# A change to a kernel

A Trainium2 kernel in Tile. Each change is traced through the code before it is run; then its result is given, and at the end why.

## The inputs

From the reference program:

~~~python
D_MODEL = 1024
BATCH = 1
SEQ = 512
DEPTH = 1
PLE_DIM = 256
EPS = 1e-6
SSD_HEADDIM = 64
SSD_INNER = D_MODEL
SSD_HEADS = SSD_INNER // SSD_HEADDIM
SSD_GROUPS = 2
SSD_STATE = 128
SSD_CONV = 4
SSD_CHUNK = 128
SSD_CONV_CH = SSD_INNER + 2 * SSD_GROUPS * SSD_STATE
CONF_CH = D_MODEL
CONF_KERNEL = 31
OFF_XBC = SSD_INNER
OFF_DT = OFF_XBC + SSD_CONV_CH
OFF_GLU = OFF_DT + SSD_HEADS
OFF_GATE = OFF_GLU + 2 * CONF_CH
N_IN = OFF_GATE + 2 * D_MODEL
N_GROUPS = 4
EXPERTS_PER_GROUP = 8
N_EXPERTS = N_GROUPS * EXPERTS_PER_GROUP
TOP_K = 2
D_EXPERT = 512
MOE_BLOCK = 256
kernel_name = 'hybrid_ssd_conformer_hmoe_block'
~~~

The reference program's inputs, by name, type and shape:

~~~text
x: float32 [1, 512, 1024]
p: float32 [1, 1, 512, 256]
norm_mix_g: float32 [1, 1024]
w_in: float32 [1, 1024, 6672]
ssd_conv_w: float32 [1, 4, 1536]
ssd_conv_b: float32 [1, 1536]
ssd_dt_bias: float32 [1, 16]
ssd_a_log: float32 [1, 16]
ssd_d: float32 [1, 16]
ssd_norm_g: float32 [1, 1024]
w_ssd_out: float32 [1, 1024, 1024]
conf_dw_w: float32 [1, 31, 1024]
conf_dw_b: float32 [1, 1024]
conf_ln_g: float32 [1, 1024]
conf_ln_b: float32 [1, 1024]
w_conf_out: float32 [1, 1024, 1024]
w_o: float32 [1, 1024, 1024]
norm_ffn_g: float32 [1, 1024]
router_group_w: float32 [1, 1024, 4]
router_group_b: float32 [1, 4]
router_expert_w: float32 [1, 1024, 32]
router_expert_b: float32 [1, 32]
expert_w_gate: float32 [1, 32, 1024, 512]
expert_w_up: float32 [1, 32, 1024, 512]
expert_w_down: float32 [1, 32, 512, 1024]
norm_ple_g: float32 [1, 1024]
w_ple_gate: float32 [1, 1024, 1024]
w_ple_proj: float32 [1, 256, 1024]
final_norm_g: float32 [1024]
~~~

## The kernel

This version passes the check below. Parts that the changes do not touch are left out, as marked.

~~~python
from collections import defaultdict
import math
from contextlib import ExitStack
import concourse.bass as bass
import concourse.tile as tile
from concourse import mybir
from concourse._compat import with_exitstack
F32 = mybir.dt.float32
F32R = mybir.dt.float32r
BF = mybir.dt.bfloat16
I32 = mybir.dt.int32
AF = mybir.ActivationFunctionType
OP = mybir.AluOpType
AX = mybir.AxisListType
D = 1024
T = 512
NT = T // 128
KD = D // 128
EPS = 1e-6
INNER = 1024
NH = 16
HD = 64
CONV_CH = 1536
OFF_XBC = INNER
OFF_DT = OFF_XBC + CONV_CH
OFF_GLU = OFF_DT + NH
OFF_GATE = OFF_GLU + 2 * D
NEXP = 32
NGRP = 4
PER = 8
DE = 512
SL = 64
ST = 32
QS = 4 * ST
PLE = 256
CK = 31
_CH = {}
# ... lines 38 to 42 left out
NCHAN = _o
NFIX = 4
PLAN = ["22 22", "22 211", "31 211", "22 211", "31 211", "22 211", "211"]
GROUPS = []
CAP = []
# ... lines 48 to 57 left out
RANK = [0] * NEXP
for _i, _b in enumerate(sorted(range(NEXP), key=lambda b: (b >= NFIX, -CAP[b], b))):
    RANK[_b] = _i
_CST = {}
PAGES = 11
BT = dict(room=8, raw=20, hi=1, page=1.27, mm=3.5, cap=5.0, sp=5, fill=[1.8, 0.9], late=[7, 2])
TUNE = dict(
# ... lines 65 to 76 left out
NCST = _o
class Parts:
    def __init__(self, tiles, n):
        self.tiles = tiles
        self.n = n
    def __getitem__(self, i):
        t = self.tiles[i[1] // self.n]
        return t[i[0], i[2]] if self.n == 1 else t[i[0], i[1] % self.n, i[2]]
class Timed:
    def __init__(self, eng, clock, cost):
        self.eng = eng
        self.clock = clock
        self.cost = cost
    def __getattr__(self, name):
        f = getattr(self.eng, name)
        def call(*a, **k):
            o = k["out"] if "out" in k else a[0] if a else None
            if o is not None and hasattr(o, "shape"):
                n = 1
                for v in o.shape[1:]:
                    n *= v
                self.clock[0] += self.cost(n, name)
            return f(*a, **k)
        return call
class Core:
    def __init__(self, nc):
        self.nc = nc
        self.pe = [0.0]
        self.dve = [0.0]
        self.vector = Timed(nc.vector, self.dve, lambda n, f: n / 960 + (0.13 if f == "scalar_tensor_tensor" else 0.07))
        self.tensor = Timed(nc.tensor, self.pe, lambda n, f: max(0.107, n / 2350))
    def __getattr__(self, name):
        return getattr(self.nc, name)
@with_exitstack
def tile_hybrid(ctx: ExitStack, tc: tile.TileContext, x, p, chan, rowv, rows, cst, w_in, w_ssd, w_conf, w_o,
                rw, eg, eu, ed, w_pg, w_pp, out, dbg=None):
    nc = Core(tc.nc)
    sb = ctx.enter_context(tc.tile_pool(name="sb", bufs=1))
    ps = ctx.enter_context(tc.tile_pool(name="ps", bufs=1, space=bass.MemoryType.PSUM))
    dr = ctx.enter_context(tc.tile_pool(name="dr", bufs=1, space=bass.MemoryType.DRAM))
    ctx.enter_context(tc.manual_schedule())
    def st(shape, dt, tag, bufs=1):
        return sb.tile(shape, dt, name=tag, tag=tag, bufs=bufs)
    def acc():
        return ps.tile([128, 512], F32, name="acc", tag="acc", bufs=6)
    def acc2():
        return ps.tile([128, 512], F32, name="acc2", tag="acc2", bufs=2)
    def mm(o, a, b, start, stop):
        nc.tensor.matmul(o, a, b, start=start, stop=stop)
        if b.dtype == F32:
            nc.pe[0] += max(0.1, 3 * o.shape[-1] / 2370)
    chv = st([128, NCHAN], F32, "chan")
    nc.gpsimd.dma_start(chv, chan)
    def ch(n, i, w=1):
        o = _CH[n][0]
        return chv[:, o + i:o + i + w]
    rwv = st([128, rowv.shape[1]], F32, "rowv")
    nc.gpsimd.dma_start(rwv, rowv.to_broadcast([128, rowv.shape[1]]))
    ident = st([128, 128], F32, "ident")
    nc.gpsimd.memset(ident, 0.0)
    nc.gpsimd.affine_select(out=ident, in_=ident, compare_op=OP.not_equal, fill=1.0, base=0,
                            pattern=[[-1, 128]], channel_multiplier=1)
    tri = st([128, 128], F32, "tri")
    nc.gpsimd.memset(tri, 1.0)
    nc.gpsimd.affine_select(out=tri, in_=tri, compare_op=OP.is_ge, fill=0.0, base=0,
                            pattern=[[1, 128]], channel_multiplier=-1)
    ones = st([128, 128], F32, "ones")
    nc.gpsimd.memset(ones, 1.0)
    identr = st([128, 128], F32R, "identr")
    nc.vector.tensor_copy(identr, ident)
    negm = st([128, 128], F32, "k2", 4)
    nc.gpsimd.memset(negm, 0.0)
    nc.gpsimd.affine_select(out=negm, in_=negm, compare_op=OP.is_ge, fill=-1e30, base=0,
                            pattern=[[1, 128]], channel_multiplier=-1)
    negr = st([128, 128], F32R, "negr")
    nc.vector.tensor_copy(negr, negm)
    def junk():
        return st([128, D], BF, "k2", 4)
    def mean_sq(ss, n, w):
        x = st([128, w], F32, "rsx", 2)
        nc.vector.tensor_scalar(x, ss, 1.0 / n, EPS, op0=OP.mult, op1=OP.add)
        return x
    def rstd_of(x, w):
        i = st([128, w], I32, "rsi")
        nc.vector.tensor_scalar(i, x.bitcast(I32), 1, None, op0=OP.logical_shift_right)
        nc.vector.tensor_scalar(i, i, -1.0, 1597463007.0, op0=OP.mult, op1=OP.add)
        nc.vector.tensor_scalar(x, x, -0.5, None, op0=OP.mult)
        r = st([128, w], F32, "rst", 3)
        y = i.bitcast(F32)
        t = st([128, w], F32, "rsx", 2)
        for _ in range(3):
            if w == 1:
                nc.vector.scalar_tensor_tensor(t, y, x, y, op0=OP.mult, op1=OP.mult)
            else:
                nc.vector.tensor_mul(t, y, y)
                nc.vector.tensor_mul(t, t, x)
            nc.vector.scalar_tensor_tensor(r, t, 1.5, y, op0=OP.add, op1=OP.mult)
            y = r
        return r
    def split_t(dsth, dstl, src, g):
        if g is not None:
            nc.scalar.activation(dsth, src, AF.Copy, scale=g)
            nc.vector.scalar_tensor_tensor(dstl, src, g, dsth, op0=OP.mult, op1=OP.subtract)
        else:
            nc.scalar.copy(dsth, src)
            nc.vector.tensor_sub(dstl, src, dsth)
    pend = {}
    def page(shape, dt, key):
        v = pend.pop(key, None)
        if v is None:
            v = st([128, 4 * T], dt, "w", PAGES)
            pend[key] = v[:, 2 * T:]
            v = v[:, :2 * T]
        return v.rearrange("p (a b) -> p a b", b=shape[2]) if len(shape) == 3 else v
    def pages(n, dt):
        k = object()
        return Parts([page([128, 2, T], dt, k) for _ in range(n)], 2)
    al = slice(None)
    LAG = TUNE["lag"]
    LEAD = TUNE["lead"]
    units = []
    loads = []
    jobs = defaultdict(list)
    state = {"pairs": 0, "n": 0, "load": 0, "room": 4, "split": 0, "lo": 0, "credit": 0, "top": 0}
    def load(src, wide):
        loads.append(dict(src=src, wide=wide))
        return loads[-1]
    def unit(src, mms, cost=0.0, plain=False):
        srcs = [] if src is None else src if isinstance(src, list) else [src]
        units.append(dict(lds=[load(s, plain) for s in srcs], mms=mms, cost=cost, plain=plain))
        return len(units) - 1
    def job(n, f, *a):
        jobs[n].append((f, a))
    tasks = []
    def task(early, late, cost, f, *a):
        tasks.append((early, late, cost, f, a))
    def pump():
        while state["load"] < len(loads):
# ... lines 215 to 218 left out
            if ld["wide"]:
                state["room"] -= 2
                ld["t"] = st([128] + list(src.shape[1:]), F32, "w", PAGES)
            else:
                state["room"] -= 1
                ld["t"] = page([128] + list(src.shape[1:]), F32, "raw")
            nc.sync.dma_start(ld["t"], src)
            state["load"] += 1
    def free(n):
        state["room"] += n
    def split_hi():
        n = state["split"]
        if n >= len(units):
            return False
        u = units[n]
        if u["lds"] and not u["plain"]:
            ld = u["lds"][0]
            if "t" not in ld:
                pump()
            if "t" not in ld:
                assert n >= NB
                return False
            u["raw"] = ld["t"]
            u["wh"], u["wl"] = [page(list(u["raw"].shape), F32R, n) for _ in range(2)]
            nc.scalar.copy(u["wh"], u["raw"])
        state["split"] += 1
        return True
    def split_lo():
        n = state["lo"]
        if n >= state["split"]:
            return
        state["lo"] += 1
        u = units[n]
        if u["lds"] and not u["plain"]:
            nc.vector.tensor_sub(u["wl"], u["raw"], u["wh"])
            free(1)
    def split():
        split_hi()
        split_lo()
    def issue(n):
        while jobs.get(n):
            f, a = jobs[n].pop(0)
            f(*a)
        balance()
    def mid():
        issue(state["n"] - 0.5)
    def fill_pe(n, room):
        while room > 0:
            t = min((t for t in tasks if t[0] <= n), key=lambda t: t[1], default=None)
            if t is None:
                return
            tasks.remove(t)
            state["credit"] -= t[2]
            room -= t[2]
            t[3](*t[4])
    def after(u):
# ... lines 275 to 278 left out
        state["credit"] = min(state["credit"] + BT["page"] * (2 if u["plain"] else 1) * len(u["lds"]) - u["cost"], BT["cap"])
        while True:
            t = min((t for t in tasks if t[0] <= n), key=lambda t: t[1], default=None)
            if t is None or (state["credit"] <= 0 and t[1] > n):
                break
            tasks.remove(t)
            state["credit"] -= t[2]
            t[3](*t[4])
    def step():
# ... lines 288 to 297 left out
        if u["plain"]:
            ws = [ld["t"] for ld in u["lds"]]
            u["mms"](ws)
            free(2 * len(ws))
        elif u["mms"] is not None:
            u["mms"](u["wh"], u["wl"])
        after(u)
    def run(upto=None):
        while state["n"] < (len(units) if upto is None else upto):
            step()
    def block(w, r0, nr, c0, ncol):
        return lambda: w[r0:r0 + nr, c0:c0 + ncol].rearrange("(k p) n -> p k n", p=128)
    P = {}
    def proj(key, w, c0, ah, alo):
        def mms(wh, wl):
            pt = acc()
            P[key] = pt
            for k in range(KD):
                if k == KD // 2:
                    mid()
                mm(pt, wh[:, k, :], ah[al, k, al], k == 0, False)
                mm(pt, wh[:, k, :], alo[al, k, al], False, False)
                mm(pt, wl[:, k, :], ah[al, k, al], False, k == KD - 1)
        return unit(block(w, 0, D, c0, 128), mms)
    def tokproj(key, w, ah, alo, n, done=None, pre=None):
        first = None
        for kb in range(4):
            def mms(wh, wl, kb=kb):
                if kb == 0:
                    P[key, n] = [acc() for _ in range(NT)]
                for c in range(NT):
                    cs = slice(c * 128, (c + 1) * 128)
                    for kk in range(2):
                        k = 2 * kb + kk
                        o = P[key, n][c]
                        mm(o, ah[al, k, cs], wh[:, kk, :], k == 0, False)
                        mm(o, ah[al, k, cs], wl[:, kk, :], False, False)
                        mm(o, alo[al, k, cs], wh[:, kk, :], False, k == KD - 1)
                    if kb == 3 and done is not None:
                        done(c)
            if kb == 3 and pre is not None:
                pre()
            i = unit(block(w, kb * 256, 256, n * 512, 512), mms)
            first = i if first is None else first
        return first
    xl, xn = [Parts([page([128, D], F32, "x") for _ in range(NT)], 1) for _ in range(2)]
    ss = st([128, NT], F32, "ss", 2)
    for c in range(NT):
        nc.sync.dma_start(xl[al, c, al], x[c * 128:(c + 1) * 128, :])
        nc.scalar.activation(junk(), xl[al, c, al], AF.Square, accum_out=ss[:, c:c + 1])
    uh = st([128, KD, T], F32R, "uh")
    ul = st([128, KD, T], F32R, "ul")
    def first_norm():
        pts = [acc() if k < 6 else acc2() for k in range(KD)]
        for c in (0, 1, 3, 2):
            if c in (0, 3):
                b = c // 2 * 2
                r = rstd_of(mean_sq(ss[:, b:b + 2], D, 2), 2)
            if c == 3:
                split_hi()
            if c == 2:
                nc.scalar.activation(xn[al, c, al], xl[al, c, al], AF.Copy, scale=r[:, 0:1])
            else:
                nc.vector.tensor_scalar(xn[al, c, al], xl[al, c, al], r[:, c % 2:c % 2 + 1], None, op0=OP.mult)
            for k in range(KD):
                nc.tensor.transpose(pts[k][:, c * 128:(c + 1) * 128], xn[al, c, slice(k * 128, (k + 1) * 128)], ident)
        split_lo()
        for k in range(KD):
            split_t(uh[:, k, :], ul[:, k, :], pts[k], ch("mix", k))
    cj = [None] * KD
    queues = []
    def fill(n):
        for i in range(n):
            if not queues:
                return
            q = queues[1 if i % 3 == 1 and len(queues) > 1 else 0]
            q.pop(0)()
            if not q:
                queues.remove(q)
    def balance():
        nc.dve[0] = max(nc.dve[0], nc.pe[0] - LAG)
        i = 0
        while queues and nc.dve[0] < nc.pe[0] + LEAD:
            q = queues[1 if i % 3 == 1 and len(queues) > 1 else 0]
            q.pop(0)()
            if not q:
                queues.remove(q)
            i += 1
    ln = {}
    def late():
        if "late" not in ln:
            t = pages(2, F32)
            ln["late"] = [t[al, i, al] for i in range(4)]
        return ln["late"]
    live = [0]
    def room_glu():
        while live[0] >= 3 and queues:
            fill(1)
        live[0] += 1
    def glu(j):
        nb = proj(("b", j), w_in, OFF_GLU + D + 128 * j, uh, ul)
        na = proj(("a", j), w_in, OFF_GLU + 128 * j, uh, ul)
        loc = {}
        def sig():
            g = st([128, CK - 1 + T], F32, "glu", 3)
            nc.gpsimd.memset(g[:, :CK - 1], 0.0)
            nc.scalar.activation(g[:, CK - 1:], P.pop(("b", j)), AF.Tanh, scale=0.5)
            loc["g"] = g
        def mul():
            g = loc["g"]
            nc.vector.scalar_tensor_tensor(g[:, CK - 1:], g[:, CK - 1:], 1.0, P.pop(("a", j)), op0=OP.add, op1=OP.mult)
            def first():
                c = st([128, T], F32, "cj", 9) if j < 6 else late()[j - 6]
                nc.scalar.activation(c, g[:, CK - 1:], AF.Identity, bias=ch("dwb", j),
                                     scale=ch("dww", CK * j + CK - 1))
                cj[j] = c
            def tap(i):
                c = cj[j]
                nc.vector.scalar_tensor_tensor(c, g[:, i:i + T], ch("dww", CK * j + i), c, op0=OP.mult, op1=OP.add)
                if i == CK - 2:
                    live[0] -= 1
                    if "sum" not in ln:
                        ln["sum"] = st([128, T], F32, "cj", 9)
                        nc.vector.tensor_copy(ln["sum"], c)
                    else:
                        nc.vector.tensor_add(ln["sum"], ln["sum"], c)
# ... lines 424 to 434 left out
    def xbc(j):
        n = proj(("x", j), w_in, OFF_XBC + 128 * j, uh, ul)
        loc = {}
        def head():
            a = st([128, T], F32, "k2", 4)
            nc.scalar.activation(a, P["x", j], AF.Identity, bias=ch("c4b", j), scale=ch("c4w", 4 * j + 3))
            loc["a"] = a
        def conv():
            pt = P.pop(("x", j))
            a = loc["a"]
            for i in range(3):
                s = 3 - i
                nc.vector.scalar_tensor_tensor(a[:, s:], pt[:, :T - s], ch("c4w", 4 * j + i), a[:, s:],
                                               op0=OP.mult, op1=OP.add)
                fill(1)
        def silu():
            a = loc["a"]
            loc["d"] = a if j < 8 else bt[:, j - 8, :] if j < 10 else ct[:, j - 10, :]
            nc.scalar.activation(loc["d"], a, AF.Silu)
        def trans():
            if not xs:
                xs.extend(pages(2, F32) for _ in range(2))
            tp = acc()
            for c in range(NT):
                nc.tensor.transpose(tp[:, c * 128:(c + 1) * 128], loc["d"][:, c * 128:(c + 1) * 128], ident)
            loc["t"] = tp
        def out_():
            v = loc["t"].rearrange("p (c n) -> p c n", n=128)
            if j < 8:
                for i, t in enumerate(xs[j // 4].tiles):
                    nc.scalar.copy(t[:, :, (j % 4) * 128:(j % 4 + 1) * 128], v[:, 2 * i:2 * i + 2, :])
            else:
                nc.scalar.copy(btok[:, :, j - 8, :], v)
        job(n + 1, head)
        job(n + 1, conv)
        job(n + 2, silu)
        if j < 10:
            job(n + 3, trans)
            job(n + 3, out_)
        return n
    z = st([128, NT, D], F32, "Z")
    def z_quarter(i):
        pt = [None, None]
        def mms(kb, wh, wl):
            if kb == 0:
                pt[:] = [acc(), acc()]
            for c in range(NT):
                if c == 2:
                    mid()
                cs = slice(c * 128, (c + 1) * 128)
                o = pt[c // 2][:, (c % 2) * 256:(c % 2 + 1) * 256]
                for kk in range(4):
                    k = 4 * kb + kk
                    mm(o, uh[al, k, cs], wh[:, kk, :], k == 0 and c % 2 == 0, False)
                    mm(o, uh[al, k, cs], wl[:, kk, :], False, False)
                    mm(o, ul[al, k, cs], wh[:, kk, :], False, k == KD - 1 and c % 2 == 1)
        def epi(b):
            nc.scalar.activation(z[:, 2 * b:2 * b + 2, i * 256:(i + 1) * 256],
                                 pt[b].rearrange("p (c n) -> p c n", n=256), AF.Silu)
        for kb in range(2):
            n = unit(block(w_in, kb * 512, 512, i * 256, 256), lambda wh, wl, kb=kb: mms(kb, wh, wl))
        for b in range(2):
            job(n + 1, epi, b)
    dtw = st([128, KD, 16], F32, "k2", 4)
    nc.gpsimd.dma_start(dtw, w_in[:, OFF_DT:OFF_DT + 16].rearrange("(k p) n -> p k n", p=128))
    S = {}
    W = [128, NT, 16]
    def sm(n, b=1):
        return st(W, F32, n, b)
    def dtw_split():
        dtp = st([128, KD, 2, 16], F32R, "m", 2)
        nc.scalar.copy(dtp[:, :, 0, :], dtw)
        nc.vector.tensor_sub(dtp[:, :, 1, :], dtw, dtp[:, :, 0, :])
        S["dtp"] = dtp
    def dt0():
        dtp = S.pop("dtp")
        pt = acc()
        for k in range(KD):
            w = dtp[:, k].rearrange("p a n -> p (a n)")
            mm(pt[:32], w, uh[:, k, :], k == 0, False)
            mm(pt[:32], w, ul[:, k, :], False, k == KD - 1)
        dh = st([32, T], F32, "hm")
        nc.scalar.copy(dh, pt[:32])
        sel2 = st([32, 16], F32, "sel2")
        nc.vector.tensor_add(sel2, ident[:32, :16], ident[:32, 16:32])
        S.update(dh=dh, sel2=sel2)
    def dt1():
        p2 = acc()
        for c in range(NT):
            mm(p2[:, c * 16:(c + 1) * 16], S["dh"][:, c * 128:(c + 1) * 128], S["sel2"], True, True)
        raw = sm("et")
        nc.vector.tensor_add(raw, p2[:, :64].rearrange("p (c n) -> p c n", n=16), rwv[:, None, 0:16].to_broadcast(W))
        e = sm("dtx", 4)
        nc.scalar.activation(e, raw, AF.Abs)
        nc.scalar.activation(e, e, AF.Exp, scale=-1.0)
        ea = st([128, 16], F32, "ea")
        nc.scalar.activation(ea, rwv[:, 16:32], AF.Exp)
        S.update(raw=raw, e=e, ea=ea)
    def dt2():
        raw, e = S["raw"], S["e"]
        q = sm("dtx", 4)
        nc.vector.tensor_scalar(q, e, 2.0, None, op0=OP.add)
        nc.vector.reciprocal(q, q)
        s = sm("dtx", 4)
        nc.vector.tensor_mul(s, e, q)
        s2 = sm("dtx", 4)
        nc.vector.tensor_mul(s2, s, s)
        a = sm("nac")
        nc.vector.tensor_scalar(a, s2, 1.0 / 17, 1.0 / 15, op0=OP.mult, op1=OP.add)
        for m in (13, 11, 9, 7, 5, 3, 1):
            nc.vector.tensor_mul(a, a, s2)
            nc.vector.tensor_scalar(a, a, 1.0 / m, None, op0=OP.add)
        nc.vector.tensor_mul(a, a, s)
        nc.vector.tensor_scalar(raw, raw, 0.0, None, op0=OP.max)
        dt = sm("dt")
# ... lines 550 to 559 left out
    def dt3():
        dta = S["dta"]
        fl = dta.rearrange("p c n -> p (c n)")
        pc = acc()
        mm(pc[:, :64], tri, fl, True, True)
        mm(pc[:, 64:128], ones, fl, True, True)
        ph = acc()
        for c in range(NT):
            mm(ph[:16, c * 128:(c + 1) * 128], dta[:, c, :], tri, True, True)
        S.update(pc=pc, ph=ph)
    def dt4():
# ... lines 571 to 592 left out
    def r3(v):
        return v.rearrange("p (h q) -> p h q", q=HD)
    B8 = [128, 8, HD]
    C = [dict() for _ in range(NT)]
    def ssd_cb(c):
        cs = slice(c * 128, (c + 1) * 128)
        pcb = acc()
        for g in range(2):
            mm(pcb[:, g * 128:(g + 1) * 128], bt[:, g, cs], ct[:, g, cs], True, True)
        cb = st([128, 2, 128], F32, "cb", 2)
        nc.scalar.copy(cb, pcb[:, :256].rearrange("p (g n) -> p g n", n=128))
        C[c]["cb"] = cb
    def ssd_decay(c, q):
        cs = slice(c * 128, (c + 1) * 128)
        pg = acc()
        mm(pg, identr, negr[:, None, :].to_broadcast([128, 4, 128]), True, False)
        for i in range(4):
            hh = 4 * q + i
# ... lines 611 to 617 left out
    def ssd_mix(c, q):
        m = C[c]["m", q]
        g = q // 2
        nc.vector.tensor_tensor(m, m, C[c]["cb"][:, g:g + 1, :].to_broadcast([128, 4, 128]), op=OP.mult)
    def ssd_diag(c, q):
        if q % 2 == 0:
            C[c]["py", q // 2] = acc2()
        for i in range(4):
            hh = 4 * q + i
            mm(C[c]["py", q // 2][:, (hh % 8) * 64:(hh % 8 + 1) * 64], C[c]["m", q][:, i, :],
               xs[hh // 8][al, c, slice((hh % 8) * 64, (hh % 8 + 1) * 64)], True, True)
    def ssd_skip(c):
        y = st([128, D], F32, "k4", 2)
        for g in range(2):
            gs = slice(g * 512, (g + 1) * 512)
            nc.vector.tensor_tensor(r3(y[:, gs]), r3(xs[g][al, c, al]),
                                    rwv[:, 32 + 8 * g:40 + 8 * g, None].to_broadcast(B8), op=OP.mult)
        C[c]["y"] = y
    def ssd_sum(c, g):
        gs = slice(g * 512, (g + 1) * 512)
        nc.vector.tensor_add(C[c]["y"][:, gs], C[c]["y"][:, gs], C[c].pop(("py", g)))
    def ssd_off(c, g):
        cs = slice(c * 128, (c + 1) * 128)
        po = acc()
        mm(po, ct[:, g, cs], prev[g], True, True)
        t = st([128, T], F32, "k2", 4)
        for i in range(8):
            nc.scalar.activation(t[:, i * HD:(i + 1) * HD], po[:, i * HD:(i + 1) * HD], AF.Copy,
                                 scale=S["et"][:, c, 8 * g + i:8 * g + i + 1])
        C[c]["off", g] = t
    def ssd_add(c, g):
        gs = slice(g * 512, (g + 1) * 512)
        nc.vector.tensor_add(C[c]["y"][:, gs], C[c]["y"][:, gs], C[c].pop(("off", g)))
    def ssd_state(c, g):
        xw = st([128, T], F32, "k2", 4)
        for i in range(8):
            nc.scalar.activation(xw[:, i * HD:(i + 1) * HD], xs[g][al, c, slice(i * HD, (i + 1) * HD)], AF.Copy,
                                 scale=S["wd"][:, c, 8 * g + i:8 * g + i + 1])
        C[c]["xw", g] = xw
    def ssd_carry(c, g):
        pst = acc()
        mm(pst, btok[:, c, g, :], C[c].pop(("xw", g)), True, True)
        if c == 0:
            prev[g] = st([128, T], F32, f"prev{g}")
            nc.scalar.copy(prev[g], pst)
        else:
            nw = prev[g]
            nc.vector.tensor_tensor(r3(nw), r3(nw), S["cd"][:, c, g * 8:(g + 1) * 8, None].to_broadcast(B8), op=OP.mult)
            nc.vector.tensor_add(nw, nw, pst)
    def ssd_gate(c):
        y = C[c]["y"]
        nc.vector.tensor_mul(y, y, z[:, c, :])
    def ssd_sq(c):
        s1 = st([128, 1], F32, "ss1", 2)
        nc.scalar.activation(junk(), C[c]["y"], AF.Square, accum_out=s1)
        C[c]["r"] = rstd_of(mean_sq(s1, INNER, 1), 1)
    def ssd_scale(c):
        nc.scalar.activation(C[c]["y"], C[c]["y"], AF.Copy, scale=C[c]["r"])
    def ssd_norm(c, k2):
# ... lines 677 to 681 left out
        pt = acc()
        for kk in range(4):
            k = 4 * k2 + kk
            nc.tensor.transpose(pt[:, kk * 128:(kk + 1) * 128], y[:, k * 128:(k + 1) * 128], ident)
        for kk in range(4):
            k = 4 * k2 + kk
            split_t(yhl["h"][al, k, cs], yhl["l"][al, k, cs], pt[:, kk * 128:(kk + 1) * 128], ch("ssdg", k))
    class Late:
        def __init__(self, key):
            self.key = key
        def __getitem__(self, i):
            return yhl[self.key][i]
# ... lines 694 to 711 left out
    def step_jobs(js):
        for o, f, a in sorted(js, key=lambda j: j[0]):
            job(o, f, *a)
    m1 = []
    def gate_sig1(j):
        if j < 2:
            m1.append(st([128, T], F32, "cj", 9))
        elif j == 2:
            t = pages(2, F32)
            m1.extend(t[al, i, al] for i in range(4))
        elif j == 6:
            m1.extend(late()[2:])
        nc.scalar.activation(m1[j], P.pop(("g", j)), AF.Tanh, scale=0.5)
    def gate_mul(j):
        nc.vector.scalar_tensor_tensor(m1[j], m1[j], 1.0, P.pop(("o", j)), op0=OP.add, op1=OP.mult)
    gc = {}
    def gate_sig2(j):
        if not gc:
            gc["t"] = st([128, KD, T], F32, "Z")
        nc.scalar.activation(gc["t"][:, j, :], P.pop(("g2", j)), AF.Tanh, scale=0.5)
    def gate_conv(j):
        n = proj(("g2", j), w_in, OFF_GATE + D + 128 * j, uh, ul)
        job(n + 1, gate_sig2, j)
    def gate_ssd(j):
        n = proj(("g", j), w_in, OFF_GATE + 128 * j, uh, ul)
        job(n + 1 if j < 2 else max(n + 1, XD + 0.5), gate_sig1, j)
    def ssd_out(j):
        n = proj(("o", j), w_ssd, 128 * j, Late("h"), Late("l"))
        job(n + 1, gate_mul, j)
        if j == KD - 1:
            job(n, free, 2)
    KIND = {"g": gate_ssd, "c": gate_conv, "u": glu, "o": ssd_out, "x": xbc, "z": z_quarter}
    seq = TUNE["seq"].split()
    at = {}
    n = 0
    for w in seq:
        at[w] = n
        n += {"z": 2, "u": 2}.get(w[0], 1) if w not in ("ssd", "ln") else 0
    f0, NLN = at["ssd"], at["ln"]
    ZD = max(at["z%d" % i] for i in range(4)) + 1
    def halve():
        nc.vector.tensor_scalar(ch("dww", 0, KD * CK), ch("dww", 0, KD * CK), 0.5, None, op0=OP.mult)
# ... lines 754 to 758 left out
    XD = math.ceil(max(j[0] for j in js if j[1] in (ssd_diag, ssd_skip)))
# ... lines 760 to 766 left out
    def ln0():
        while queues:
            fill(2)
        pm = acc()
        mm(pm, ones, ln["sum"], True, True)
        ln["pm"] = pm
    def ln1(j):
        nc.vector.scalar_tensor_tensor(cj[j], ln["pm"], -1.0 / D, cj[j], op0=OP.mult, op1=OP.add)
        t = ln["sum"] if j == 0 else st([128, T], F32, "k2", 4)
        nc.scalar.activation(t, cj[j], AF.Square)
        ln["sq", j] = t
    def ln_add(j):
        if j == 0:
            ln["pv"] = acc()
        t = ln.pop(("sq", j))
        for c in range(NT):
            mm(ln["pv"][:, c:c + 1], t[:, c * 128:(c + 1) * 128], ones[:, 0:1], j == 0 and c == 0,
               j == KD - 1 and c == NT - 1)
    def ln2():
        r = rstd_of(mean_sq(ln["pv"][:, :NT], D, NT), NT)
        t = st([128, NT, 128], F32, "hm")
        w = [128, NT, 128]
        nc.vector.tensor_tensor(t, ident[:, None, :].to_broadcast(w), r[:, :, None].to_broadcast(w), op=OP.mult)
        ln["rd"] = t
    def ln_rs():
        ln["rs"] = acc()
        mm(ln["rs"], ones, ln["rd"].rearrange("p c n -> p (c n)"), True, True)
    cm = {}
    def ln3(j):
# ... lines 796 to 809 left out
    def mix_out(j):
        if not mx:
            mx["h"] = st([128, KD, T], F32R, "uh")
            mx["l"] = st([128, KD, T], F32R, "ul")
        sg = gc["t"][:, j, :]
        nc.vector.scalar_tensor_tensor(sg, sg, 1.0, P.pop(("c", j)), op0=OP.add, op1=OP.mult)
        nc.vector.tensor_add(sg, sg, m1[j])
        split_t(mx["h"][al, j, al], mx["l"][al, j, al], sg, 0.5)
# ... lines 818 to 823 left out
        pt = []
# ... lines 825 to 847 left out
        def __init__(self, key):
            self.key = key
        def __getitem__(self, i):
            return mx[self.key][i]
    hh_ = {}
    def load_h():
        h = st([128, NT, D], F32, "Z")
        for c in range(NT):
            nc.sync.dma_start(h[:, c, :], x[c * 128:(c + 1) * 128, :])
        hh_["h"] = h
    pj = {}
    def p_load():
        pj["p"] = page([128, NT, PLE], F32, "p")
        nc.gpsimd.dma_start(pj["p"], p.rearrange("(c t) n -> t c n", t=128))
    def p_tr(k):
        pt = acc()
        for c in range(NT):
            nc.tensor.transpose(pt[:, c * 128:(c + 1) * 128], pj["p"][:, c, k * 128:(k + 1) * 128], ident)
        if k == 0:
            pj["h"], pj["l"] = [page([128, 2, T], F32R, "ph") for _ in range(2)]
        split_t(pj["h"][:, k, :], pj["l"][:, k, :], pt, None)
    def p_mm(c, wh, wl):
        pj["s"] = pt = acc()
        cs = slice(c * 128, (c + 1) * 128)
        for k in range(2):
            mm(pt, pj["h"][:, k, cs], wh[:, k, :], k == 0, False)
            mm(pt, pj["h"][:, k, cs], wl[:, k, :], False, False)
            mm(pt, pj["l"][:, k, cs], wh[:, k, :], False, k == 1)
    def p_out(n, c):
        if c % 2 == 0:
            pj["o", n, c // 2] = page([128, 2, T], F32, "po")
        nc.scalar.activation(pj["o", n, c // 2][:, c % 2, :], pj.pop("s"), AF.Copy, scale=0.5)
    NO = len(units)
# ... lines 881 to 883 left out
    NB = len(units)
    for i in range(4, 0, -1):
        job(NB - i, free, 2 if i > 1 else BT["raw"] - BT["room"] - 6)
    def add_h(c, n):
        hv = hh_["h"][:, c, n * 512:(n + 1) * 512]
        nc.vector.tensor_add(hv, hv, P["o2", n][c])
    R = {}
    def rout_load():
        gf = st([128, D], F32, "bt")
        nc.gpsimd.dma_start(gf, rows[0:1, :].to_broadcast([128, D]))
        rws = st([128, KD, 36], F32, "glu", 3)
        nc.gpsimd.dma_start(rws, rw.rearrange("(k p) n -> p k n", p=128))
        R.update(gf=gf, rws=rws)
    def rout_scale():
        rws = R["rws"]
        nc.vector.tensor_tensor(rws, rws, ch("ffng", 0, KD)[:, :, None].to_broadcast([128, KD, 36]), op=OP.mult)
        R["ss"] = st([128, NT, 2], F32, "ss", 2)
        R["pl"] = acc2()
    def rout_sq(c, n):
        hv = hh_["h"][:, c, n * 512:(n + 1) * 512]
        j = st([128, 512], BF, "k2", 4)
        nc.scalar.activation(j, hv, AF.Square, accum_out=R["ss"][:, c, n:n + 1])
    def rout_tr(c, n):
        hv = hh_["h"][:, c, n * 512:(n + 1) * 512]
        pt = acc()
        for k in range(4):
            nc.tensor.transpose(pt[:, k * 128:(k + 1) * 128], hv[:, k * 128:(k + 1) * 128], ident)
        t = st([128, 4, 128], F32, "k2", 4)
        nc.scalar.copy(t, pt.rearrange("p (k n) -> p k n", n=128))
        R["t", c, n] = t
    def rout_mm(c, n):
        t = R.pop(("t", c, n))
        for k in range(4):
            mm(R["pl"][:, c * 36:(c + 1) * 36], t[:, k, :], R["rws"][:, 4 * n + k, :],
               n == 0 and c == 0 and k == 0, n == 1 and c == NT - 1 and k == 3)
    def rout_ms():
        R["x"] = mean_sq(R["ss"][:, :, 0], D, NT)
    def rout_g(c, n):
        ns = slice(n * 512, (n + 1) * 512)
        t = st([128, 512], F32, "cj", 9)
        nc.vector.tensor_mul(t.rearrange("t (k p) -> t p k", k=KD),
                             hh_["h"][:, c, ns].rearrange("t (p k) -> t p k", k=KD),
                             R["gf"][:, ns].rearrange("t (p k) -> t p k", k=KD))
        R["g", c, n] = t
    def rout_tok(c):
        add_h(c, 1)
        rout_sq(c, 1)
        rout_g(c, 1)
        if c > 1:
            rout_mm(c - 2, 1)
        if c:
            rout_tr(c - 1, 1)
    def table(f):
        nc.scalar.activation(st([128, 1], F32, "ss1", 2), ones[:, 0:1], f)
    banks = []
    CS = {}
    def rout_small():
        for t in ("prev1", "hm", "prev0"):
            banks.append([st([128, 512], F32, t), 0])
        CS["t"] = small([128, NCST])
        nc.gpsimd.dma_start(CS["t"], cst)
        CS["zero"] = small([128, 1])
        for n, v in (("tri", tri), ("ones", ones)):
            CS[n] = st([128, 128], BF, "dtx", 4)
            nc.vector.tensor_copy(CS[n], v)
        nc.gpsimd.memset(CS["zero"], 0.0)
    def cs_(n):
        o, w = _CST[n]
        return CS["t"][:, o:o + w]
    def small(shape):
        n = 1
        for v in shape[1:]:
            n *= v
        b = next(b for b in banks if b[1] + n <= 512)
        v = b[0][:shape[0], b[1]:b[1] + n]
        b[1] += n
        if len(shape) == 3:
            v = v.rearrange("p (a b) -> p a b", b=shape[2])
        elif len(shape) == 4:
            v = v.rearrange("p (a b c) -> p a b c", b=shape[2], c=shape[3])
        return v
    job(NO, rout_load)
# ... lines 966 to 975 left out
    G = {}
    def weights(w, b):
        if b < NFIX:
            v = w[b]
        else:
            if b not in G:
                G[b] = nc.sync.value_load(R["eid"][0:1, b:b + 1], min_val=0, max_val=NEXP - 1)
            v = w[bass.ds(G[b], 1)].rearrange("o a n -> (o a) n")
        return v.rearrange("(p k) n -> p k n", p=128)
    XT = {}
    HT = {}
    PG = {}
    PY = {}
    GW = {gi: QS * len(g) for gi, g in enumerate(GROUPS)}
    def strips(o, a, ws, quad, start, stop):
        for (b, j0, ns), w in zip(quad, ws):
            for j in range(j0, j0 + ns):
                js = slice(j * ST, (j + 1) * ST)
                nc.tensor.matmul(o[js], a[:, js], w, start=start, stop=stop)
    def gu_unit(gi, q, i, kp):
        quad = GROUPS[gi][q]
        def mms(ws):
            if kp == 0:
                PG[gi, q, i] = acc()
            for kk in range(4):
                k = 4 * kp + kk
                strips(PG[gi, q, i], XT[gi, k // 2][:, k % 2, q * QS:(q + 1) * QS], [w[:, kk, :] for w in ws], quad,
                       k == 0, k == KD - 1)
        return unit([lambda b=m[0]: weights((eg, eu)[i], b)[:, 4 * kp:4 * kp + 4, :] for m in quad], mms, BT["mm"],
                    True)
    def d_unit(gi, q, fp):
        quad = GROUPS[gi][q]
        def mms(ws):
            if fp == 0:
                PY[gi, q] = [acc2(), acc2()]
            for f in (2 * fp, 2 * fp + 1):
                for n in range(2):
                    strips(PY[gi, q][n], HT[gi, q][:, f, :], [w[:, f % 2, n * 512:(n + 1) * 512] for w in ws], quad,
                           f == 0, f == 3)
        return unit([lambda b=m[0]: weights(ed, b)[:, 2 * fp:2 * fp + 2, :] for m in quad], mms, BT["mm"], True)
    def hid_act(gi, q):
        t = st([128, DE], F32, "k2", 4)
        nc.scalar.activation(t, PG.pop((gi, q, 0)), AF.Silu)
        HT[gi, q] = t
    def hid_mul(gi, q):
        t = st([128, DE], F32, "k2", 4)
        nc.vector.tensor_mul(t.rearrange("s (f p) -> s p f", f=4), HT[gi, q].rearrange("s (p f) -> s p f", f=4),
                             PG.pop((gi, q, 1)).rearrange("s (p f) -> s p f", f=4))
        HT[gi, q] = t
    def hid_tr(gi, q):
        pt = acc()
        for f in range(4):
            nc.tensor.transpose(pt[:, f * 128:(f + 1) * 128], HT[gi, q][:, f * 128:(f + 1) * 128], ident)
        t = st([128, 4, QS], F32, "m", 2)
        nc.scalar.copy(t, pt.rearrange("p (f s) -> p f s", s=QS))
        HT[gi, q] = t
    def one_hot(gi):
        if gi == 0:
            G["ohs"] = st([128, 2, NT, 2 * QS], F32R, "w", PAGES)
        return G["ohs"][:, gi % 2]
    def hot(gi, q):
        if q == 0:
            G["oh", gi] = one_hot(gi)
        for b, j0, ns in GROUPS[gi][q]:
            r = ns * ST
            o = q * QS + j0 * ST
            nc.vector.tensor_tensor(G["oh", gi][:, :, o:o + r], cs_("slot")[:, None, :r].to_broadcast([128, NT, r]),
                                    R["pos"][:, :, b:b + 1].to_broadcast([128, NT, r]), op=OP.is_equal)
    def hot_first(c):
        if c == 0:
            G["oh", 0] = one_hot(0)
        w = [128, 4, 2 * ST]
        nc.vector.tensor_tensor(G["oh", 0][:, c].rearrange("p (j s) -> p j s", s=2 * ST),
                                cs_("slot")[:, None, :2 * ST].to_broadcast(w),
                                R["pos"][:, c, :4, None].to_broadcast(w), op=OP.is_equal)
    def disp_mm(gi, kp, pt, a):
        w = GW[gi]
        for kk in range(2):
            k = 2 * kp + kk
            for c in range(NT):
                mm(pt[:, kk * w:(kk + 1) * w], R[("u2h", "u2l")[a]][:, c, k * 128:(k + 1) * 128],
                   G["oh", gi][:, c, :w], a == 0 and kk == 0 and c == 0, a == 1 and kk == 1 and c == NT - 1)
    def disp_out(gi, kp, pt):
        w = GW[gi]
        t = st([128, 2, w], F32, "cj", 9)
        nc.scalar.copy(t, pt[:, :2 * w].rearrange("p (k s) -> p k s", k=2))
        XT[gi, kp] = t
    def disp(gi, kp):
        pt = acc()
        for a in range(2):
            disp_mm(gi, kp, pt, a)
        disp_out(gi, kp, pt)
    def back(gi, q):
        oh = G["oh", gi]
        po = acc()
        for c in range(NT):
            mm(po[:, c * 128:(c + 1) * 128], oh[:, c, q * QS:(q + 1) * QS], identr, True, True)
        t = st([128, T], F32R, "glu", 3)
        nc.scalar.copy(t, po)
# ... lines 1075 to 1086 left out
    def y_hi(gi, q, n):
        if n == 0:
            G["y", gi, q] = [st([128, D], F32R, t, b) for t, b in ((("ct", 1), ("btok", 1)), (("k4", 2), ("bt", 1)))[q]]
        ns = slice(n * 512, (n + 1) * 512)
        nc.scalar.activation(G["y", gi, q][0][:, ns], PY[gi, q][n], AF.Copy, scale=G["gt", gi, q])
    def y_lo(gi, q, n):
        a, b = G["y", gi, q]
        ns = slice(n * 512, (n + 1) * 512)
        nc.vector.scalar_tensor_tensor(b[:, ns], PY[gi, q][n], G["gt", gi, q], a[:, ns], op0=OP.mult, op1=OP.subtract)
    def combine(gi, c, n):
        po = acc()
        nq = len(GROUPS[gi])
        for q in range(nq):
            for a in range(2):
                mm(po, G["oht", gi, q][:, c * 128:(c + 1) * 128], G["y", gi, q][a][:, n * 512:(n + 1) * 512],
                   q == 0 and a == 0, q == nq - 1 and a == 1)
        hv = hh_["h"][:, c, n * 512:(n + 1) * 512]
        nc.vector.tensor_add(hv, hv, po)
    def p_unit(n):
        def mms(wh, wl):
            for c in range(NT):
                p_mm(c, wh, wl)
                p_out(n, c)
        return unit(lambda: w_pp.rearrange("(k p) n -> p k n", p=128)[:, :, n * 512:(n + 1) * 512], mms, 5.5)
    def fill_now(room):
        fill_pe(state["n"], room)
# ... lines 1113 to 1161 left out
    NC = len(units)
    E = {}
    def e_sq(c, n):
        hv = hh_["h"][:, c, n * 512:(n + 1) * 512]
        j = st([128, 512], BF, "k2", 4)
        nc.scalar.activation(j, hv, AF.Square, accum_out=E["ss"][:, c, n:n + 1])
    def e_rstd(cs):
        t = st([128, len(cs)], F32, "dt")
        nc.vector.scalar_tensor_tensor(t, E["ss"][:, cs[0]:cs[-1] + 1, 1], 1.0 / D, E["x"][:, cs[0]:cs[-1] + 1],
                                       op0=OP.mult, op1=OP.add)
        return rstd_of(t, len(cs))
    def e_ms():
        E["x"] = st([128, NT], F32, "dtA")
        nc.vector.tensor_scalar(E["x"], E["ss"][:, :, 0], 1.0 / D, EPS, op0=OP.mult, op1=OP.add)
    def e_all():
        e_ms()
        E["r"] = st([128, NT], F32, "et")
        nc.vector.tensor_scalar(E["r"], e_rstd(range(NT)), 0.5, None, op0=OP.mult)
    def e_tr(k):
        if k == 0:
            E["h"] = st([128, KD, T], F32R, "uh")
            E["l"] = st([128, KD, T], F32R, "ul")
        pt = acc()
        for c in range(NT):
            nc.tensor.transpose(pt[:, c * 128:(c + 1) * 128], hh_["h"][:, c, k * 128:(k + 1) * 128], ident)
        split_t(E["h"][:, k, :], E["l"][:, k, :], pt, ch("pleg", k))
    def e_mm(o, c, k, wh, wl):
        cs = slice(c * 128, (c + 1) * 128)
        mm(o, E["h"][:, k, cs], wh, k == 0, False)
        mm(o, E["h"][:, k, cs], wl, False, False)
        mm(o, E["l"][:, k, cs], wh, False, k == KD - 1)
    def e_gate(c, n, pt, cols=slice(0, 512)):
        sg = st([128, T], F32, "k2", 4)[:, cols]
        nc.scalar.activation(sg, pt, AF.Tanh, scale=E["r"][:, c:c + 1])
        nc.vector.scalar_tensor_tensor(sg, sg, 1.0, pj["o", n, c // 2][:, c % 2, cols], op0=OP.add, op1=OP.mult)
        hv = hh_["h"][:, c, n * 512 + cols.start:n * 512 + cols.stop]
        nc.vector.tensor_add(hv, hv, sg)
    def e_gain(c):
        E["o", c] = page([128, D], F32, "eo")
        ns = slice(0, 512)
        nc.gpsimd.tensor_mul(E["o", c][:, ns], hh_["h"][:, c, ns], E["gf"][:, ns])
    def e_out(c, r):
        o = E["o", c]
# ... lines 1205 to 1216 left out
        def first(wh, wl):
            if kb == 0:
                P["pg", 0] = [acc() for _ in range(NT)]
            for c in range(NT):
                for kk in range(2):
                    e_mm(P["pg", 0][c], c, 2 * kb + kk, wh[:, kk, :], wl[:, kk, :])
# ... lines 1223 to 1226 left out
            def prod(c, cols):
                pt = acc()[:, cols]
                for k in range(KD):
                    wh, wl = E["w", k // 2]
                    e_mm(pt, c, k, wh[:, k % 2, cols], wl[:, k % 2, cols])
                return pt
# ... lines 1233 to 1250 left out
    NE = len(units)
# ... lines 1252 to 1280 left out
    def half(t, c, n):
        return t[:, c].rearrange("t (k p) -> t k p", k=KD)[:, :, n * 64:(n + 1) * 64]
# ... lines 1283 to 1286 left out
    def u2_lo(n, c):
        t = R.pop(("g", c, n)).rearrange("t (k p) -> t k p", k=KD)
        nc.vector.scalar_tensor_tensor(half(R["u2l"], c, n), t, rs[:, c:c + 1], half(R["u2h"], c, n),
                                       op0=OP.mult, op1=OP.subtract)
    lg = small([128, NT, 36])
    nc.vector.tensor_tensor(lg, R["pl"][:, :NT * 36].rearrange("p (c n) -> p c n", n=36),
                            rs[:, :, None].to_broadcast([128, NT, 36]), op=OP.mult)
    nc.vector.tensor_tensor(lg, lg, rwv[:, None, 48:84].to_broadcast([128, NT, 36]), op=OP.add)
    desc = cs_("desc")[:, None, :]
    def argmax1(v, n):
        w = [128, NT, n]
        mx_ = small([128, NT, 1])
        nc.vector.tensor_reduce(mx_, v, axis=AX.X, op=OP.max)
        e = small(w)
        nc.vector.tensor_tensor(e, v, mx_.to_broadcast(w), op=OP.is_equal)
        nc.vector.tensor_tensor(e, e, desc[:, :, PER - n:].to_broadcast(w), op=OP.mult)
        m2 = small([128, NT, 1])
        nc.vector.tensor_reduce(m2, e, axis=AX.X, op=OP.max)
        nc.vector.tensor_tensor(e, e, m2.to_broadcast(w), op=OP.is_equal)
        return mx_, e
# ... lines 1307 to 1329 left out
    for c in range(NT):
        o = pp[:, c * NEXP:(c + 1) * NEXP]
        mm(o, CS["tri"], asg[:, c, :], True, c == 0)
        for b in range(c):
            mm(o, CS["ones"], asg[:, b, :], False, b == c - 1)
# ... lines 1335 to 1343 left out
    def order0():
        pc = acc()
        for c in range(NT):
            mm(pc[:, :NEXP], CS["ones"], asg[:, c, :], c == 0, c == NT - 1)
        R["pc"] = pc
# ... lines 1349 to 1361 left out
    def order2():
        pe_ = acc()
        mm(pe_[:, :NEXP], cs_("eid")[:NEXP].to_broadcast([NEXP, 128]), R["perm"][:NEXP, :NEXP], True, True)
        mm(pe_[:, NEXP:2 * NEXP], R["col"][:NEXP].to_broadcast([NEXP, 128]), R["perm"][:NEXP, :NEXP], True, True)
        R["pe"] = pe_
    def order3():
        eidf = small([128, NEXP])
        nc.vector.tensor_copy(eidf, R["pe"][:, :NEXP])
        eid = st([1, NEXP], I32, "wd")
        nc.vector.tensor_copy(eid, eidf[0:1])
        over = small([128, NEXP])
        nc.vector.tensor_sub(over, R["pe"][:, NEXP:2 * NEXP], cs_("cap"))
        R.update(eid=eid, eidf=eidf, over=over)
# ... lines 1375 to 1386 left out
        nc.vector.tensor_tensor(g8, s1h, w1.to_broadcast(W8), op=OP.mult)
        nc.vector.tensor_tensor(ein2, s2h, w2.to_broadcast(W8), op=OP.mult)
# ... lines 1389 to 1391 left out
    def order5():
        pt = acc()
        for c in range(NT):
            nc.tensor.transpose(pt[:N2, c * 128:(c + 1) * 128], pw[:, c, :], ident)
        pwt = st([N2, T], F32, "k2", 4)
        nc.scalar.copy(pwt, pt[:N2])
        R["pwt"] = pwt
    def order6():
        po = acc()
        for c in range(NT):
            mm(po[:, c * N2:(c + 1) * N2], R["pwt"][:, c * 128:(c + 1) * 128], R["perm"], True, True)
        R["po"] = po
    def order7():
        pov = R["po"][:, :NT * N2].rearrange("p (c n) -> p c n", n=N2)
        pos = small([128, NT, NEXP])
        nc.vector.tensor_copy(pos, pov[:, :, :NEXP])
        R["pos"] = pos
        gat = st([128, NT, 2, NEXP], F32R, "cb", 2)
        nc.vector.tensor_copy(gat[:, :, 0], pov[:, :, NEXP:])
        nc.vector.tensor_sub(gat[:, :, 1], pov[:, :, NEXP:], gat[:, :, 0])
        R["gat"] = gat
    def order8():
        ext = small([128, NEXP])
        nc.vector.tensor_scalar(ext, R["over"], 0.0, None, op0=OP.is_gt)
        for i in range(1, T // SL):
            nc.vector.scalar_tensor_tensor(ext, R["over"], 32.0 * SL * i, ext, op0=OP.is_gt, op1=OP.add)
        tot = small([128, 1])
        nc.vector.tensor_reduce(tot, ext, axis=AX.X, op=OP.add)
        ntot = st([1, 1], I32, "cd")
        nc.vector.tensor_copy(ntot, tot[0:1])
        icnt = small([128, 1])
        nc.vector.memset(icnt, 0.0)
        R.update(ext=ext, ntot=ntot, icnt=icnt)
    state["top"] = NE
    for i, f in enumerate((order0, order4, order1, order2, order3, order5, order6, order7, order8)):
        job(NB + (i + 1) // 2, f)
    pts = [acc() for _ in range(4)]
    for a in range(2):
        for k in range(4):
            disp_mm(0, k, pts[k], a)
    for k in range(4):
        disp_out(0, k, pts[k])
        if k % 2:
            step()
# ... lines 1436 to 1440 left out
    with tc.For_i(0, n_ext):
# ... lines 1442 to 1482 left out
            nc.vector.tensor_scalar(oh[:, c, :], cs_("slot")[:, :SL], pcol[:, c:c + 1], None, op0=OP.is_equal)
# ... lines 1484 to 1493 left out
        for c in range(NT):
            mm(po[:SL, c * 128:(c + 1) * 128], oh[:, c, :], identr, True, True)
        oht = st([SL, T], F32R, "glu", 3)
        nc.scalar.copy(oht, po[:SL])
# ... lines 1498 to 1502 left out
        nc.vector.tensor_add(gt, gt, pg[:SL, 1:2])
        def piece(w, shape, r0):
            t = st(shape, F32, "k4", 2)
            v = w[bass.ds(ereg, 1)].rearrange("o a n -> (o a) n")
            v = v.rearrange("(k p) n -> p k n", p=128) if w is ed else v.rearrange("(p k) n -> p k n", p=128)
            nc.sync.dma_start(t, v[:, r0:r0 + shape[1], :])
            v = t.rearrange("p k n -> p (k n)")
            r = []
# ... lines 1511 to 1529 left out
        pt = acc()
        for i, v in enumerate(gu):
            for f in range(4):
                mm(pt[:, i * 256 + f * 64:i * 256 + (f + 1) * 64], v[:, f * 128:(f + 1) * 128], cs_("i2"), True, True)
        hd = st([128, 4, SL], F32, "k2", 4)
        nc.scalar.activation(hd, pt[:, :256].rearrange("p (f s) -> p f s", s=SL), AF.Silu)
# ... lines 1536 to 1539 left out
        py = [acc2(), acc2()]
# ... lines 1541 to 1568 left out
    E["gf"] = st([128, D], F32, "bt")
    nc.gpsimd.dma_start(E["gf"], rows[1:2, :].to_broadcast([128, D]))
    for k in range(4):
        e_tr(k)
# ... lines 1573 to 1582 left out
_INS = ["x", "p", "chan", "rowv", "rows", "cst", "w_in", "w_ssd_out", "w_conf_out", "w_o", "rw", "eg", "eu", "ed",
        "w_ple_gate", "w_ple_proj"]
def layout(i):
    import numpy as np
    def cols(v, w):
        v = np.asarray(v)
        return v.reshape(-1, 128, *v.shape[1:]).swapaxes(0, 1).reshape(128, w)
    a = {}
    a["x"] = np.asarray(i["x"])[0]
    a["p"] = np.asarray(i["p"])[0, 0]
    parts = [("mix", i["norm_mix_g"][0]), ("c4w", np.asarray(i["ssd_conv_w"])[0].T), ("c4b", i["ssd_conv_b"][0]),
             ("ssdg", i["ssd_norm_g"][0]), ("dww", np.asarray(i["conf_dw_w"])[0].T), ("dwb", i["conf_dw_b"][0]),
             ("lng", i["conf_ln_g"][0]), ("lnb", i["conf_ln_b"][0]), ("pleg", i["norm_ple_g"][0]),
             ("ffng", i["norm_ffn_g"][0])]
    a["chan"] = np.concatenate([cols(v, _CH[n][1]) for n, v in parts], axis=1)
    a["rowv"] = np.concatenate([np.asarray(i[n])[0] for n in ("ssd_dt_bias", "ssd_a_log", "ssd_d", "router_group_b",
                                                             "router_expert_b")])[None]
    a["rows"] = np.stack([np.asarray(i["norm_ffn_g"])[0], np.asarray(i["final_norm_g"])])
# ... lines 1601 to 1603 left out
    def put(n, v):
        o, w = _CST[n]
        c[:len(v), o:o + w] = v
    put("slot", np.tile(np.arange(1, 2 * SL + 1), (128, 1)))
    put("desc", np.tile(np.arange(PER, 0, -1), (128, 1)))
    put("sel", p64[:, None] % NEXP == e32[None])
    put("rank", np.where(p64[:, None] // NEXP == p64[None] // NEXP, np.array(RANK)[p64 % NEXP][None], -1))
    put("addv", np.tile(31 - e32 + np.where(e32 < NFIX, (NFIX - e32) * 65536, 0), (128, 1)))
    put("cap", np.tile([32 * (c + 1) - 0.5 + (65536 * (NFIX - b) if b < NFIX else 0) for b, c in enumerate(CAP)],
                       (128, 1)))
    put("cap0", np.tile(CAP, (128, 1)))
# ... lines 1615 to 1618 left out
    a["rw"] = np.concatenate([np.asarray(i["router_group_w"])[0], np.asarray(i["router_expert_w"])[0]], axis=1)
    for n, s in (("w_in", "w_in"), ("w_ssd_out",) * 2, ("w_conf_out",) * 2, ("w_o",) * 2, ("eg", "expert_w_gate"),
                 ("eu", "expert_w_up"), ("ed", "expert_w_down"), ("w_ple_gate",) * 2, ("w_ple_proj",) * 2):
        a[n] = np.asarray(i[s])[0]
    return {n: np.ascontiguousarray(a[n]) for n in _INS}
def kernel(**inputs):
    import concourse.bacc as bacc
    from concourse.bass_utils import run_bass_kernel_spmd
    arrays = layout(inputs)
    nc = bacc.Bacc("TRN2", target_bir_lowering=False, num_devices=1)
    args = [nc.dram_tensor(n, arrays[n].shape, mybir.dt.from_np(arrays[n].dtype), kind="ExternalInput").ap()
            for n in _INS]
    args.append(nc.dram_tensor("out", (T, D), F32, kind="ExternalOutput").ap())
    with tile.TileContext(nc) as tc:
        tile_hybrid(tc, *args)
    r = run_bass_kernel_spmd(nc, [arrays], core_ids=[0])
    return r.results[0]["out"].reshape(1, T, D)
~~~

## The check

Each version is built for the chip and then run in the instruction-level simulator with its race detector on. The run must end, and the outputs must be finite and agree with the reference within bounds. A version can fail by a data race, a semaphore race, a deadlock, NaN or inf, wrong values, a read of memory that it has not written, or a refusal by the build. The simulator fills memory that was never written with NaN and refuses most reads of bytes that still belong to an earlier tile. Tile gives a tile its slot at its first write; tiles of one tag take their slots in the order in which the code first writes them, while other ready work may be reordered; a deadlock over slots is found when the kernel is built. The race detector takes semaphore waits and drains, with what follows from them, as order. Queue order serves between TensorE's matmuls and transposes, except in the row-tile case below; on another engine it does not order a compute instruction's write after an earlier compute instruction's read, whatever the distance. It also counts as data races, when nothing orders them, two engines on one PSUM bank and 32-partition quadrant, reads included; two matmuls from different row tiles of one tiling mode into one bank and quadrant; and two Pool instructions in which different Q7 cores both read or both write the same 16 partitions, the cores being counted from each operand's start partition. A wait on an engine's compute instruction covers its earlier compute instructions. Most reads of SBUF or PSUM bytes last written under another tensor's name are refused, padding included.

## Change 1, to the kernel above

~~~diff
--- before.py
+++ after.py
@@ -126,12 +126,10 @@
         if b.dtype == F32:
             nc.pe[0] += max(0.1, 3 * o.shape[-1] / 2370)
     chv = st([128, NCHAN], F32, "chan")
-    nc.gpsimd.dma_start(chv, chan)
     def ch(n, i, w=1):
         o = _CH[n][0]
         return chv[:, o + i:o + i + w]
     rwv = st([128, rowv.shape[1]], F32, "rowv")
-    nc.gpsimd.dma_start(rwv, rowv.to_broadcast([128, rowv.shape[1]]))
     ident = st([128, 128], F32, "ident")
     nc.gpsimd.memset(ident, 0.0)
     nc.gpsimd.affine_select(out=ident, in_=ident, compare_op=OP.not_equal, fill=1.0, base=0,
@@ -150,6 +148,12 @@
                             pattern=[[1, 128]], channel_multiplier=-1)
     negr = st([128, 128], F32R, "negr")
     nc.vector.tensor_copy(negr, negm)
+    nc.gpsimd.dma_start(chv, chan)
+    nc.gpsimd.dma_start(rwv, rowv.to_broadcast([128, rowv.shape[1]]))
+    def warm(n):
+        pt = acc()
+        for _ in range(n):
+            nc.tensor.matmul(pt, identr, identr[:, None, :].to_broadcast([128, 4, 128]), start=True, stop=True)
     def junk():
         return st([128, D], BF, "k2", 4)
     def mean_sq(ss, n, w):
@@ -348,12 +352,14 @@
     uh = st([128, KD, T], F32R, "uh")
     ul = st([128, KD, T], F32R, "ul")
     def first_norm():
+        warm(12)
         pts = [acc() if k < 6 else acc2() for k in range(KD)]
         for c in (0, 1, 3, 2):
             if c in (0, 3):
                 b = c // 2 * 2
                 r = rstd_of(mean_sq(ss[:, b:b + 2], D, 2), 2)
             if c == 3:
+                warm(4)
                 split_hi()
             if c == 2:
                 nc.scalar.activation(xn[al, c, al], xl[al, c, al], AF.Copy, scale=r[:, 0:1])
@@ -496,7 +502,7 @@
         for b in range(2):
             job(n + 1, epi, b)
     dtw = st([128, KD, 16], F32, "k2", 4)
-    nc.gpsimd.dma_start(dtw, w_in[:, OFF_DT:OFF_DT + 16].rearrange("(k p) n -> p k n", p=128))
+    nc.scalar.dma_start(dtw, w_in[:, OFF_DT:OFF_DT + 16].rearrange("(k p) n -> p k n", p=128))
     S = {}
     W = [128, NT, 16]
     def sm(n, b=1):
~~~

### Trace

1. The hunks in order.
 - The `chv` and `rwv` loads stay on `nc.gpsimd` but move below the `negr` copy.
 - A helper `warm(n)` is added. It takes one `acc()` tile (PSUM tag `acc`, bufs=6, [128,512] F32, one bank) and issues n matmuls from `identr`.
 - `first_norm` gains `warm(12)` before `pts`, and `warm(4)` at `c == 3` before `split_hi()`.
 - The `dtw` load (tag `k2`, 4 slots) moves from `nc.gpsimd` to `nc.scalar`.

2. Moved loads. Does anything read `chv` or `rwv` between the old and new positions? The lines between are memsets and `affine_select` on `ident`, `tri`, `ones` and `negm`, plus the copies `nc.vector.tensor_copy(identr, ident)` and `nc.vector.tensor_copy(negr, negm)`. None names either tile. The first printed readers, `ch("mix", k)` in `split_t` and `rwv[:, None, 0:16]` in `dt1`, come later in the trace, so each tile is still written under its own name before it is read.

3. Operands of `warm`. The stationary operand is `identr` [128,128] F32R. The moving operand is `identr[:, None, :].to_broadcast([128, 4, 128])`, 4*128 = 512 columns. The output is 512 fp32 = 2048 B, exactly one bank. `identr` is fully written by the vector copy before `first_norm`. SBUF operands and a PSUM output suit TensorE. The values stay finite, each product being a copy of the identity, and nobody reads them. Each of the n matmuls has start=True and overwrites the bank from the same full-array tile position, so queue order on TensorE serves. Legality closes here.

4. The `dtw` load on the scalar queue. It is a plain F32 to F32 copy with no cast, which a DMA from ACT may do. As for slots, `k2` is first written by `negm`, then by four `junk()` tiles, then by `dtw`. `negm` is freed after the `negr` copy, and the fifth `k2` tile takes its slot. `dtw`, the sixth, needs the first junk tile gone, whose only accessor is an earlier Square on ACT. Nothing behind the DMA is needed to free that slot. The descriptor count is 128 partitions times 8 runs over 16 engines, 64 per side, far under the limit. This one is harmless.

5. `warm(12)`. Count `acc` first writes: the warm tile W0 takes one slot. `pts = [acc() if k < 6 else acc2() for k in range(KD)]` then makes six acc and two acc2 tiles, first written by the transposes at c=0. `pts[0]` to `pts[4]` fill the other five slots. `pts[5]` needs W0's slot, and W0's last accessor is the twelfth matmul, already ahead on TensorE. So all six acc slots now belong to `pts[0..5]`, and both acc2 slots to `pts[6]` and `pts[7]`.

6. Middle trip, c=1: transposes go into columns 128:256 of the same eight tiles. No new tile appears and none is released.

7. Third trip, c=3. `r` is recomputed, then `warm(4)` calls `acc()` and writes a new tile W1, the eighth acc tile against six slots. Which slot can be free? W0's went to `pts[5]`. A slot of `pts[0..5]` comes free only after all accessors of that tile. Those include the transposes still to come at c=3 and c=2, `nc.tensor.transpose(pts[k][:, c * 128:(c + 1) * 128], ...)`, and then `split_t(uh[:, k, :], ul[:, k, :], pts[k], ch("mix", k))`, which stands after the whole c loop.

8. Is there another way out? W1's first matmul sits on TensorE ahead of the c=3 transposes. It waits for `pts[0]` to be released, `pts[0]` waits for `split_t`, and `split_t` waits for transposes queued behind W1 on the same engine. That is a cycle if TensorE work keeps the written order. The kernel enters `tc.manual_schedule()`, and its own bookkeeping emits consumers before taking a slot: `while live[0] >= 3 and queues: fill(1)` precedes a new `glu` tile, and `room` counts the pages. That only makes sense where later-written work does not jump ahead. If ready transposes could pass the blocked matmul, the cycle would open. TensorE itself completes matmuls in program order.

9. The position of `split_hi()` after `warm(4)` does not help: it takes `w` pages, writes `wh` on ACT and frees no PSUM tile. Before the change, the loop took no tile beyond its eight, so this demand is new.

10. Weighing. The moved loads, the scalar-queue DMA, the operands and `warm(12)` all close. The remaining fault is `warm(4)`, which requests a seventh concurrent acc slot while the six holders need TensorE work written behind it. It would be met on every run with the written order kept, before any output exists. The forecast is that the build finds a deadlock over the `acc` slots. The doubt is whether other ready work is moved past the blocked matmul.

Verdict before the run: it deadlocks (chance of passing: 9 in 100).

### Result

The version deadlocked.

~~~text
DeadlockException: Deadlock detected!
Tile glu_1013 (needed by I-1014, InstMemset from kernel.py::409) is waiting for a slot of tag 'glu' (without tag= or offset=, a tile's tag is its name) of pool 'sb' (bufs=3); all of that tag's slots are held by glu_407, glu_516, glu_751.
Tile acc_192 (needed by I-193, InstMatmult from kernel.py::99) is waiting for a slot of tag 'acc' (without tag= or offset=, a tile's tag is its name) of pool 'ps' (bufs=6); all of that tag's slots are held by acc_132, acc_133, acc_134, acc_135, acc_136, acc_137.
If the tiles on a line above must be live at the same time, raise bufs= for their tag or give some of them another tag.
  line 1638, in kernel: with tile.TileContext(nc) as tc:
~~~

## Trying a fix

Steps 7 and 8 found it: `acc_192`, first written by I-193, is the `warm(4)` tile, and `acc_132` to `acc_137` are `pts[0]` to `pts[5]`. The `glu_1013` line is likely a consequence. The repair supplies an output already owned: the unwritten columns 256:512 of `pts[0]`.

~~~diff
--- before.py
+++ after.py
@@ -151,8 +151,8 @@
     nc.gpsimd.dma_start(chv, chan)
     nc.gpsimd.dma_start(rwv, rowv.to_broadcast([128, rowv.shape[1]]))
-    def warm(n):
-        pt = acc()
+    def warm(n, pt):
+        w = [128, pt.shape[-1] // 128, 128]
         for _ in range(n):
-            nc.tensor.matmul(pt, identr, identr[:, None, :].to_broadcast([128, 4, 128]), start=True, stop=True)
+            nc.tensor.matmul(pt, identr, identr[:, None, :].to_broadcast(w), start=True, stop=True)
     def junk():
         return st([128, D], BF, "k2", 4)
@@ -353,5 +353,5 @@
     ul = st([128, KD, T], F32R, "ul")
     def first_norm():
-        warm(12)
+        warm(12, acc())
         pts = [acc() if k < 6 else acc2() for k in range(KD)]
         for c in (0, 1, 3, 2):
@@ -360,5 +360,5 @@
                 r = rstd_of(mean_sq(ss[:, b:b + 2], D, 2), 2)
             if c == 3:
-                warm(4)
+                warm(8, pts[0][:, 256:512])
                 split_hi()
             if c == 2:
~~~

No seventh `acc` tile is requested inside the loop. Eight matmuls of 256 columns stream as many columns as four of 512. They leave the data of trips 0 and 1 alone, and the transposes of trips 3 and 2 overwrite columns 256:512 in TensorE queue order. Clearing the bank's written-bits hurts nothing, since no group accumulates there. The remaining risk is that the `glu` wait has a cause of its own, or that the larger `nc.pe` clock shifts later work badly; both look small. Chance of passing: 88 in 100.

The patched version passed the check.

The build and the simulator run confirm that the deadlock was the one over `acc`. The `glu` wait went with it, so it needed no mend of its own. The patch cures the fault and keeps both warm-ups; it gives up only the second one's bank of its own, and columns 256:512 of `pts[1]` would serve as well. The moved loads passed along with the rest, not alone, and the patched version was not run on a chip.

## Why change 1 failed

The deciding rule, from the message and the code, is that a tile needs a free slot of its tag at its first write, and a slot returns only after the last use of its holder. Before the change, the only PSUM tiles that the c loop of `first_norm` wrote were the eight that it held from c=0 on, so no matmul in it could wait for `split_t`, which stands after the loop.

On a chip. The build stops while the instructions are being ordered, so no program exists and nothing reaches a chip.

The trace in hindsight. The forecast was right, by the true cause. Steps 5, 7 and 8 decided it.

Step 9 is false in "the loop took no tile beyond its eight": `mean_sq` and `rstd_of` take four SBUF tiles at c=0 and four at c=3 (tags rsx, rsi, rst). It holds only for PSUM.

Step 8 left open whether later ready transposes could pass the blocked matmul; the deadlock settles that they did not free a slot here. The trace did not foresee the `glu` line. The failing build did not reach the moved loads at run time; the patched version keeps them and passed the simulator.

To carry over. When a change takes a new tile, in PSUM or SBUF, count the slots of its tag held by tiles whose last use is written after the new tile's first write. If they fill bufs=, the new first write waits on work written behind it. That is a deadlock when the work waits in turn for the new write, for instance because it stands behind it on the same engine and `tc.manual_schedule()` keeps the written order.
